# A change to a kernel

A Trainium2 kernel in Tile for eight cores. Each change is traced through the code before it is run; then its result is given, and at the end why.

## The inputs

From the reference program:

~~~python
D_MODEL = 1024
BATCH = 1
SEQ = 2048
DEPTH = 1
CHUNK = 64
D_MIX = D_MODEL
SWA_HEAD_DIM = 64
SWA_HEADS = (D_MIX // 2) // SWA_HEAD_DIM
SWA_KV_HEADS = 2
SWA_WIDTH = SWA_HEADS * SWA_HEAD_DIM
SWA_KV_WIDTH = SWA_KV_HEADS * SWA_HEAD_DIM
WINDOW = 128
WINDOW_CHUNKS = WINDOW // CHUNK
HGRN_HEAD_DIM = 128
HGRN_WIDTH = D_MIX - SWA_WIDTH
HGRN_HEADS = HGRN_WIDTH // HGRN_HEAD_DIM
IN_SIZES = (SWA_WIDTH, SWA_KV_WIDTH, SWA_KV_WIDTH,
            HGRN_WIDTH, HGRN_WIDTH, HGRN_WIDTH, HGRN_WIDTH)
D_IN = sum(IN_SIZES)
IN_SPLITS = [int(v) for v in np.cumsum(IN_SIZES)[:-1]]
MEM_LEN = 256
XATTN_HEADS = 4
XATTN_HEAD_DIM = D_MODEL // XATTN_HEADS
D_FF = ((8 * D_MODEL // 3 + 255) // 256) * 256
RMS_EPS = 1e-6
NEG_INF = -1e30
kernel_name = "hymba_swa_sink_hgrn2_xattn_layer"
_drawn_inputs = setup_float32
def setup_float32(seed: int = 0) -> dict:
    key = jax.random.key(0)
    ks = jax.random.split(key, 24)
    f32 = jnp.float32
    def nrm(k, shape, scale):
        return jax.random.normal(k, shape, f32) * scale
    def gain(k, shape):
        return 1.0 + 0.05 * jax.random.normal(k, shape, f32)
    return {
        "x": nrm(ks[0], (BATCH, SEQ, D_MODEL), 1.0),
        "mem": nrm(ks[1], (BATCH, MEM_LEN, D_MODEL), 1.0),
        "w_in": nrm(ks[2], (DEPTH, D_MODEL, D_IN), D_MODEL ** -0.5),
        "sinks": nrm(ks[3], (DEPTH, SWA_HEADS), 0.5),
        "hgrn_lb": nrm(ks[4], (DEPTH + 1, HGRN_WIDTH), 0.1),
        "hgrn_onorm": gain(ks[5], (DEPTH, HGRN_HEAD_DIM)),
        "w_out": nrm(ks[6], (DEPTH, D_MIX, D_MODEL), D_MIX ** -0.5),
        "g_mix_pre": gain(ks[7], (DEPTH, D_MODEL)),
        "g_mix_post": gain(ks[8], (DEPTH, D_MODEL)),
        "g_mem": gain(ks[9], (DEPTH, D_MODEL)),
        "g_x_pre": gain(ks[10], (DEPTH, D_MODEL)),
        "g_x_post": gain(ks[11], (DEPTH, D_MODEL)),
        "wq_x": nrm(ks[12], (DEPTH, D_MODEL, D_MODEL), D_MODEL ** -0.5),
        "wk_x": nrm(ks[13], (DEPTH, D_MODEL, D_MODEL), D_MODEL ** -0.5),
        "wv_x": nrm(ks[14], (DEPTH, D_MODEL, D_MODEL), D_MODEL ** -0.5),
        "wo_x": nrm(ks[15], (DEPTH, D_MODEL, D_MODEL), D_MODEL ** -0.5),
        "g_ffn_pre": gain(ks[16], (DEPTH, D_MODEL)),
        "g_ffn_post": gain(ks[17], (DEPTH, D_MODEL)),
        "w_gate": nrm(ks[18], (DEPTH, D_MODEL, D_FF), D_MODEL ** -0.5),
        "w_up": nrm(ks[19], (DEPTH, D_MODEL, D_FF), D_MODEL ** -0.5),
        "w_down": nrm(ks[20], (DEPTH, D_FF, D_MODEL), D_FF ** -0.5),
    }
def setup_float32(seed=0):
    import zlib
    import numpy as np
    out = dict(_drawn_inputs(seed))
    spreads = {}
    factors = {'sinks': 8.0, 'hgrn_lb': 5.468}
    for name, (base, spread) in spreads.items():
        noise = np.random.default_rng([zlib.crc32(name.encode()), seed]).standard_normal(out[name].shape)
        drawn = base * np.exp(spread * noise) if base else spread * noise
        out[name] = __import__('jax').numpy.asarray(drawn.astype(out[name].dtype))
    for name, factor in factors.items():
        out[name] = (out[name] * factor).astype(out[name].dtype)
    return out
def setup_inputs():
    return {k: jnp.asarray(v).astype(jnp.bfloat16) for k, v in setup_float32(0).items()}
~~~

## The kernel

This version passes the check below. Parts that the changes do not touch are left out, as marked.

~~~python
from concourse import mybir, bass
from concourse.masks import make_identity
from concourse.libnrt import PhysicalAddress
from concourse.replica_groups import get_dma_mask_from_physical, logical_to_physical_core_id
F32 = mybir.dt.float32
BF = mybir.dt.bfloat16
I32 = mybir.dt.int32
ALU = mybir.AluOpType
AF = mybir.ActivationFunctionType
AX = mybir.AxisListType
ET = mybir.EngineType
GROUPS = [list(range(8))]
EPS = 1e-6
NEG = -1e30
LNX = -2.772588722239781
QLN = -3.119162312519754
def input_shard_spec():
    return {
        "x": (None, ("core_a", "core_b", "hbm"), None),
        "mem": (None, "hbm", None),
        "wk_x": (None, None, ("core_a", "core_b")),
        "wv_x": (None, None, ("core_a", "core_b")),
        "wq_x": (None, None, ("core_a", "core_b")),
        "wo_x": (None, ("core_a", "core_b"), None),
    }
def kernel(tc, ins, outs):
    with tc.manual_schedule(engines={ET.PE, ET.Activation, ET.DVE, ET.SP}):
        layer(tc, ins, outs)
def layer(tc, ins, outs):
# ... lines 30 to 32 left out
    V, S, P, T = nc.vector, nc.scalar, nc.gpsimd, nc.tensor
    def bc(ap, n):
        return ap.unsqueeze(len(ap.shape)).to_broadcast(list(ap.shape) + [n])
    with (
        tc.sbuf_pool(name="const", bufs=1) as cst,
        tc.sbuf_pool(name="wts", bufs=8) as wp,
        tc.sbuf_pool(name="res", bufs=1) as res,
        tc.psum_pool(name="mm", bufs=4) as mmp,
        tc.psum_pool(name="bk", bufs=4) as bkp,
    ):
        def wtile(shape):
            return wp.tile(shape, BF, tag="w", name="w")
        def mm():
            return [mmp.tile([128, 512], F32, tag="mm", name="mm") for _ in range(2)]
        def col(ps, a0, a1):
            return ps[a0 // 512][:, a0 % 512:a0 % 512 + a1 - a0]
        def tps():
            return bkp.tile([128, 8, 128], BF, tag="bk", name="tp")
        def bank():
            return bkp.tile([128, 512], F32, tag="bk", name="bank")
        pid_p = nc.gpsimd.partition_id()
        pid_v = nc.vector.partition_id()
        ph1 = tc.sbuf_pool(name="ph1", bufs=1)
        a = ph1.__enter__()
        def kn(src):
            return src.rearrange("(k p) n -> p k n", p=128)
        w_in = kn(ins["w_in"][0])
        def load_w(src):
            w = wtile([128, 8, 512])
            ld = nc.sync.dma_start(out=w[:, :, 0:src.shape[2]], in_=src)
            return w, ld
        def hold(ld, trigger):
            tc.add_manual_dep(ld.ins, trigger.ins.name, mybir.DependencyInfo(mybir.DependencyClass.Sync, mybir.DependencyReason.DATA), reason="dma order")
        gst = cst.tile([8, 128], BF, name="gst")
        S.dma_start(out=gst[:], in_=ins["g_mix_pre"][0].rearrange("(k p) -> k p", p=128))
        S.preload_act_table_set("natural_log_exp_and_others")
        xt = res.tile([128, 2, 1024], BF, name="xt")
        for t in range(2):
            nc.sync.dma_start(out=xt[:, t, :], in_=ins["x"][0, t * 128:(t + 1) * 128, :])
        w_f = wtile([128, 8, 512])
        for c in (slice(0, 256), slice(256, 512)):
            nc.sync.dma_start(out=w_f[:, :, c], in_=w_in[:, :, 1280 + c.start:1280 + c.stop])
        gst2 = cst.tile([32, 128], BF, name="gst2")
        for i, nm in enumerate(["g_mem", "g_x_pre", "g_ffn_pre"]):
            nc.sync.dma_start(out=gst2[i * 8:(i + 1) * 8, :], in_=ins[nm][0].rearrange("(k p) -> k p", p=128))
        nc.sync.dma_start(out=gst2[24:32, :], in_=ins["hgrn_lb"].rearrange("l (h d) -> (l h) d", d=128))
        w_i, _ = load_w(w_in[:, :, 1792:2304])
        mem = a.tile([128, 1024], BF, name="mem", tag="mem")
        nc.sync.dma_start(out=mem[:], in_=ins["mem"][0])
        w_kv, _ = load_w(w_in[:, :, 512:768])
        w_qa, _ = load_w(w_in[:, :, 0:512])
        onm = cst.tile([128, 128], BF, name="onm")
        nc.sync.dma_start(out=onm[:], in_=ins["hgrn_onorm"].to_broadcast([128, 128]))
        snk = cst.tile([128, 4], BF, name="snk")
        for j in range(2):
            nc.sync.dma_start(out=snk[j * 64:(j + 1) * 64, :], in_=ins["sinks"].rearrange("a (t j) -> a j t", j=2)[:, j].to_broadcast([64, 4]))
        w_q, _ = load_w(w_in[:, :, 768:1280])
        wkv_x = wtile([128, 2, 8, 256])
        nc.sync.dma_start(out=wkv_x[:, 0], in_=kn(ins["wk_x"][0]))
        nc.sync.dma_start(out=wkv_x[:, 1], in_=kn(ins["wv_x"][0]))
        wqo_x = wtile([128, 2, 8, 256])
        wo_v = wqo_x[:, 1].rearrange("p k n -> p (k n)").rearrange("p (k n) -> p k n", k=2)
        ident = cst.tile([128, 128], BF, name="ident")
        make_identity(nc, ident[:])
        lnq = cst.tile([128, 1], F32, name="lnq")
        V.memset(lnq[:], QLN)
        warm = bkp.tile([128, 512], F32, tag="bk", name="warm")
        for i in range(17):
            T.matmul(warm[:, 0:128], lhsT=ident[:], rhs=ident[:], start=True, stop=True)
        epsc = cst.tile([128, 1], F32, name="epsc")
        V.memset(epsc[:], EPS)
        lnx = cst.tile([128, 1], F32, name="lnx")
        V.memset(lnx[:], LNX)
        zero = cst.tile([128, 1], F32, name="zero")
        V.memset(zero[:], 0.0)
        g_all = res.tile([128, 8, 1024], BF, name="g_all")
        h_all = res.tile([128, 8, 1024], BF, name="h_all")
        u_all = res.tile([128, 8, 512], BF, name="u_all")
        l_all = res.tile([128, 8, 4], F32, name="l_all")
        kv_all = res.tile([128, 8, 256], BF, name="kv_all")
        yT = res.tile([128, 8, 256], BF, name="yT")
        junk = res.tile([128, 1, 1024], BF, name="junk")
        junk2 = a.tile([128, 1024], BF, name="junk2", tag="E1")
        nhalf = cst.tile([128, 4], F32, name="nhalf")
        P.memset(nhalf[:], -0.5)
        def rstd(ms, n, eps=True):
            r = cst.tile([128, n], F32, name="rs", tag="rs%d" % n, bufs=4)
            if eps:
                v = cst.tile([128, n], F32, name="rv", tag="rv%d" % n, bufs=4)
                V.tensor_scalar(out=v[:], in0=ms, scalar1=EPS, scalar2=None, op0=ALU.add)
                ms = v[:]
            P.tensor_tensor(out=r[:], in0=ms, in1=nhalf[:, 0:n], op=ALU.pow)
            return r
        def rstd_act(ms, n, bias=None, eps=None):
            r = cst.tile([128, n], F32, name="ra", tag="ra%d" % n, bufs=4)
            S.activation(out=r[:], in_=ms, func=AF.Ln, bias=epsc[:] if eps is None else eps)
            S.activation(out=r[:], in_=r[:], func=AF.Exp, scale=-0.5, bias=zero[:] if bias is None else bias)
            return r
        def meansq(in_, eng=None):
            ms = cst.tile([128, 1], F32, name="ms", tag="ms", bufs=6)
            d = in_.shape[-1]
            if eng is V:
                V.scalar_tensor_tensor(out=junk2[:, 0:d], in0=in_, scalar=1.0 / 1024, in1=in_, op0=ALU.mult, op1=ALU.mult, accum_out=ms[:])
            else:
                S.activation(out=junk[:, 0, 0:d], in_=in_, func=AF.Square, scale=1.0 / 32, accum_out=ms[:])
            return ms
        with tc.collective(replica_groups=GROUPS, shared_outs=[g_all[:], h_all[:], u_all[:], l_all[:], kv_all[:]], sems=5) as cc:
            def gather(i, dst, src):
                inc = cc.remote_dma_broadcast_einops(dst, src, remote_sem=cc.sems[i], repeat="R p f -> S p R f")
                cc.wait_inc(cc.sems[i], inc, acquire=[dst])
                return cc.last_trigger
            mas, mvs = [], []
            for t in range(2):
                mv_ = meansq(xt[:, t, 512:1024], V)
                ve = cst.tile([128, 1], F32, name="ve", tag="rv1", bufs=4)
                V.tensor_scalar(out=ve[:], in0=mv_[:], scalar1=EPS, scalar2=None, op0=ALU.add)
                mvs.append(ve)
            gtp = bkp.tile([128, 40], BF, tag="bk", name="gtp")
            T.transpose(gtp[:, 0:8], gst[:], ident[0:8, 0:8])
            for i in range(11):
                T.matmul(warm[:, 0:128], lhsT=ident[:], rhs=ident[:], start=True, stop=True)
            gT = cst.tile([128, 40], BF, name="gT")
            gTf = cst.tile([128, 32], F32, name="gTf")
            g_mix, g_mem, g_x, g_ffn = (gT[:, i * 8:(i + 1) * 8] for i in range(4))
            uT = a.tile([128, 8, 256], BF, name="uT")
            def xin(t, xr):
                un = a.tile([128, 1024], BF, name="un", tag="un", bufs=2)
                for c in (slice(0, 512), slice(512, 1024)):
                    V.tensor_scalar(out=un[:, c], in0=xt[:, t, c], scalar1=xr[:], scalar2=None, op0=ALU.mult)
                return un
            def tr_split(src, n):
                tp = [tps(), tps()]
                for k in range(8):
                    T.transpose(tp[k >= n][:, k - n * (k >= n), :], src[:, k * 128:(k + 1) * 128], ident[:])
                return tp
            def scale_evac(dst, tp, n, g, gf):
                for c in (slice(0, 2), slice(2, n)):
                    V.tensor_tensor(out=dst[:, c], in0=tp[0][:, c], in1=bc(g[:, c], 128), op=ALU.mult)
                for k in range(n, 8):
                    S.mul(dst[:, k], tp[1][:, k - n], gf[:, k:k + 1])
            def warm_up(n):
                for i in range(n):
                    T.matmul(warm[:, 0:128], lhsT=ident[:], rhs=ident[:], start=True, stop=True)
            V.tensor_copy(out=gT[:, 0:8], in_=gtp[:, 0:8])
            V.tensor_copy(out=gTf[:, 0:8], in_=gtp[:, 0:8])
            xrs = [rstd_act(meansq(xt[:, t, 0:512])[:], 1, eps=mvs[t][:]) for t in range(2)]
            un = xin(0, xrs[0])
            tp = tr_split(un[:], 5)
            scale_evac(uT[:, :, 0:128], tp, 5, g_mix, gTf[:, 0:8])
            un = xin(1, xrs[1])
            warm_up(6)
            own = uT
            vio = cst.tile([128, 16], I32, name="vio")
            P.iota(vio[:], pattern=[[1, 16]], base=-7, channel_multiplier=0)
            vsel = cst.tile([128, 8], F32, name="vsel")
            P.tensor_copy(out=vsel[:], in_=vio[:, bass.ds(7 - pid_p, 8)])
            cio = a.tile([128, 8, 64], I32, name="cio", tag="un", bufs=2)
            for hf in range(2):
                P.iota(cio[hf * 64:(hf + 1) * 64], pattern=[[0, 8], [1, 64]], base=0, channel_multiplier=-1)
            rst = a.tile([128, 1024], BF, name="rst", tag="rst")
            P.memset(rst[:], 1.0)
            P.memset(rst[:].rearrange("p (h r) -> p h r", h=4)[:, :, 0:1], 0.0)
            def proj_T(w):
                ps = mm()
                for h in range(4):
                    for k in range(8):
                        T.matmul(col(ps, h * 256, (h + 1) * 256), lhsT=w[:, k, h * 128:(h + 1) * 128], rhs=own[:, k, :], start=k == 0, stop=k == 7)
                return ps
            def proj_N(w, ps, t):
                for k in range(8):
                    T.matmul(ps, lhsT=own[:, k, t * 128:(t + 1) * 128], rhs=w[:, k, :], start=k == 0, stop=k == 7)
            pf = mm()
            for t in range(2):
                for h in range(4):
                    if t == 0 and h == 2:
                        tp = tr_split(un[:], 5)
                        scale_evac(uT[:, :, 128:256], tp, 5, g_mix, gTf[:, 0:8])
                        gtp = bkp.tile([128, 40], BF, tag="bk", name="gtp")
                        T.transpose(gtp[:, 8:40], gst2[:], ident[0:32, 0:32])
                        V.tensor_copy(out=gT[:, 8:40], in_=gtp[:, 8:40])
                        V.tensor_copy(out=gTf[:, 8:32], in_=gtp[:, 8:32])
                    if t == 0 and h < 2:
                        if h == 0:
                            for i, k in enumerate((0, 1, 5, 6, 2, 3, 4, 7)):
                                for h_ in range(2):
                                    T.matmul(col(pf, h_ * 256, h_ * 256 + 128), lhsT=w_f[:, k, h_ * 128:(h_ + 1) * 128], rhs=own[:, k, 0:128], start=i == 0 and h_ == 0, stop=i == 7, skip_group_check=True)
                        continue
                    for k in range(8):
                        T.matmul(col(pf, h * 256 + t * 128, h * 256 + (t + 1) * 128), lhsT=w_f[:, k, h * 128:(h + 1) * 128], rhs=own[:, k, t * 128:(t + 1) * 128], start=k == 0, stop=k == 7)
            dl = cst.tile([128, 4], F32, name="dl")
            V.tensor_sub(out=dl[:], in0=gT[:, 32:36], in1=gT[:, 36:40])
            lb = cst.tile([128, 4], F32, name="lb")
            omlb = cst.tile([128, 4], F32, name="omlb")
            nomlb = cst.tile([128, 4], F32, name="nomlb")
            S.activation(out=lb[:], in_=dl[:], func=AF.Sigmoid)
            S.activation(out=omlb[:], in_=dl[:], func=AF.Sigmoid, scale=-1.0)
            V.tensor_scalar(out=nomlb[:], in0=omlb[:], scalar1=-1.0, scalar2=None, op0=ALU.mult)
            mlt = cst.tile([128, 8], F32, name="mlt")
            V.tensor_scalar(out=mlt[:], in0=vsel[:], scalar1=0.0, scalar2=None, op0=ALU.is_lt)
            eq0 = cst.tile([128, 1], F32, name="eq0")
            V.tensor_scalar(out=eq0[:], in0=vsel[:, 0:1], scalar1=0.0, scalar2=NEG, op0=ALU.is_equal, op1=ALU.mult)
            ones = cst.tile([128, 128], BF, name="ones")
            V.memset(ones[:], 1.0 / 64)
            mrow = cst.tile([128, 128], BF, name="mrow")
            V.tensor_scalar(out=mrow[:], in0=ones[:], scalar1=eq0[:], scalar2=None, op0=ALU.mult)
            cmask = cst.tile([128, 8, 64], I32, name="cmask")
            V.tensor_scalar(out=cmask[:], in0=cio[:], scalar1=0, scalar2=None, op0=ALU.is_ge)
            mms = meansq(mem[:], V)
            mr = rstd(mms[:], 1)
            mn = a.tile([128, 1024], BF, name="mn", tag="q4")
            V.tensor_scalar(out=mn[:], in0=mem[:], scalar1=mr[:], scalar2=None, op0=ALU.mult)
            sg = a.tile([128, 1024], F32, name="sg", tag="sg")
            for i in range(2):
                S.activation(out=sg[:, i * 512:(i + 1) * 512], in_=pf[i][:], func=AF.Sigmoid)
            S.preload_act_table_set("natural_log_exp_and_others")
            lf = a.tile([128, 1024], F32, name="lf", tag="lf")
            kf = a.tile([128, 1024], BF, name="kf", tag="kf")
            for h in range(4):
                c = slice(h * 256, (h + 1) * 256)
                S.activation(out=lf[:, c], in_=sg[:, c], func=AF.Ln, scale=omlb[:, h:h + 1], bias=lb[:, h:h + 1])
                P.tensor_scalar(out=kf[:, c], in0=sg[:, c], scalar1=nomlb[:, h:h + 1], scalar2=omlb[:, h:h + 1], op0=ALU.mult, op1=ALU.add)
            pi = mm()
            proj_N(w_i, pi[0][:], 0)
            proj_N(w_i, pi[1][:], 1)
            S.preload_act_table_set("exp_and_others")
            vh = a.tile([128, 2, 4, 128], BF, name="vh")
            for t in range(2):
                S.copy(vh[:, t].rearrange("p h v -> p (h v)"), pi[t][:])
            B = a.tile([128, 1024], F32, name="B", tag="sq")
            for c in (slice(0, 512), slice(512, 1024)):
                V.tensor_tensor_scan(out=B[:, c], data0=rst[:, c], data1=lf[:, c], initial=0.0, op0=ALU.mult, op1=ALU.add)
            B4 = B[:].rearrange("p (h c r) -> p h c r", h=4, c=4)
            Bc = B[:].rearrange("p (c r) -> p c r", r=64)
            lt = a.tile([128, 4], F32, name="lt")
            V.tensor_copy(out=lt[:], in_=B4[:, :, 3, 63])
            gather(0, l_all[:], lt[:])
            Bd = a.tile([128, 1024], F32, name="Bd", tag="lf")
            V.tensor_tensor(out=Bd[:].rearrange("p (c r) -> p c r", r=64), in0=Bc, in1=Bc[:, :, 31:32].to_broadcast([128, 16, 64]), op=ALU.subtract)
            ar = a.tile([128, 3, 4, 4], F32, name="ar")
            er = a.tile([128, 4, 16], F32, name="er")
            st = a.tile([128, 4, 4], F32, name="st")
            V.memset(st[:, :, 0:1], 0.0)
            V.tensor_copy(out=st[:, :, 1:4], in_=B4[:, :, 0:3, 63])
            V.tensor_sub(out=ar[:, 0], in0=B4[:, :, :, 63], in1=B4[:, :, :, 31])
            V.tensor_sub(out=ar[:, 1], in0=B4[:, :, :, 31], in1=st[:])
            V.tensor_sub(out=ar[:, 2], in0=B4[:, :, :, 63], in1=st[:])
            def c16(t):
                return t[:].rearrange("p (c r) -> p c r", r=64)
            kv = a.tile([128, 6, 128], BF, name="kv")
            kT = kv[:].rearrange("p t d -> p (t d)")
            pkv = mm()
            for k in range(8):
                T.matmul(pkv[0][:, 0:256], lhsT=w_kv[:, k, 0:128], rhs=own[:, k, :], start=k == 0, stop=k == 7)
            S.copy(kv[:, 1:3].rearrange("p t d -> p (t d)"), pkv[0][:, 0:256])
            for kt in range(2):
                for k in range(8):
                    T.matmul(pkv[1][:, kt * 128:(kt + 1) * 128], lhsT=own[:, k, (1 - kt) * 128:(2 - kt) * 128], rhs=w_kv[:, k, 128:256], start=k == 0, stop=k == 7)
            E2 = a.tile([128, 1024], BF, name="E2", tag="E2")
            S.activation(out=E2[:], in_=Bd[:], func=AF.Exp, scale=-1.0)
            S.copy(kv[:, 3:5].rearrange("p t d -> p (t d)"), pkv[1][:, 0:256])
            kv_trig = gather(4, kv_all[:], kv[:, 2:4].rearrange("p t d -> p (t d)"))
            hold(nc.sync.dma_start(out=wqo_x[:, 0], in_=kn(ins["wq_x"][0])), kv_trig)
            hold(nc.sync.dma_start(out=wo_v, in_=kn(ins["wo_x"][0])), kv_trig)
            S.activation(out=er[:, 0:3].rearrange("p a (h c) -> p a h c", c=4), in_=ar[:], func=AF.Exp)
            S.activation(out=er[:, 3].rearrange("p (h c) -> p h c", c=4), in_=st[:], func=AF.Exp)
            k2 = a.tile([128, 1024], BF, name="k2")
            V.tensor_tensor(out=k2[:], in0=kf[:], in1=E2[:], op=ALU.mult)
            k3 = a.tile([128, 1024], BF, name="k3")
            k3i = P.tensor_tensor(out=c16(k3), in0=c16(k2), in1=bc(er[:, 0, :], 64), op=ALU.mult)
            lm = a.tile([128, 8, 4], F32, name="lm")
            P.tensor_tensor(out=lm[:], in0=l_all[:], in1=bc(mlt[:], 4), op=ALU.mult)
            cs = a.tile([128, 7, 4], F32, name="cs")
            P.memset(cs[:, 6, :], 0.0)
            for j in range(5, -1, -1):
                P.tensor_tensor(out=cs[:, j, :], in0=cs[:, j + 1, :], in1=lm[:, j + 1, :], op=ALU.add)
            wj = a.tile([128, 7, 4], F32, name="wj")
            dg = a.tile([128, 4, 7, 128], BF, name="dg")
            pqa = mm()
            def qa(h):
                for k in range(8):
                    T.matmul(col(pqa, h * 256, (h + 1) * 256), lhsT=w_qa[:, k, h * 128:(h + 1) * 128], rhs=own[:, k, :], start=k == 0, stop=k == 7)
            q2 = a.tile([128, 2, 4, 2, 64], BF, name="q2")
            def q2_ev(j):
                for par in range(2):
                    o = q2[j * 64:(j + 1) * 64, :, :, par, :]
                    i_ = pqa[j][par * 64:(par + 1) * 64, :].rearrange("p (t c q) -> p t c q", t=2, c=4)
                    if par == 0:
                        S.mul(o, i_, 0.125)
                    else:
                        V.tensor_scalar(out=o, in0=i_, scalar1=0.125, scalar2=None, op0=ALU.mult)
# ... lines 323 to 325 left out
            E1 = a.tile([128, 1024], BF, name="E1", tag="E1")
# ... lines 327 to 329 left out
            onh = cst.tile([128, 128], BF, name="onh")
            V.tensor_scalar(out=onh[:], in0=onm[:], scalar1=0.5, scalar2=None, op0=ALU.mult)
            nsnk = cst.tile([128, 4], F32, name="nsnk")
# ... lines 333 to 339 left out
            mT = a.tile([128, 8, 128], BF, name="mT")
            scale_evac(mT, tpm, 4, g_mem, gTf[:, 8:16])
            k3m = a.tile([128, 4, 2, 128], BF, name="k3m")
# ... lines 343 to 352 left out
            for c in range(4):
                t_ = a.tile([128, 4, 256], BF, name="pc%d" % c, tag="pc%d" % (c % 2)) if c < 2 else pc[c - 2]
                if c < 2:
                    P.memset(t_[:, :, 192:256] if c % 2 == 0 else t_[:, :, 0:64], 0.0)
                pc.append(t_)
            st_s = {}
            def swa_scores(c):
# ... lines 360 to 372 left out
            def swa_red(c):
                nm = a.tile([128, 4], F32, name="nm", bufs=4)
                for j in range(2):
                    V.tensor_reduce(out=nm[:, j * 2:j * 2 + 2], in_=st_s[c][j], axis=AX.X, op=ALU.max, negate=True)
                V.tensor_tensor(out=nm[:], in0=nm[:], in1=nsnk[:], op=ALU.min)
                es = a.tile([128, 4], F32, name="es", bufs=4)
                V.tensor_sub(out=es[:], in0=nm[:], in1=nsnk[:])
                st_s[c] = (st_s[c], nm, es)
            def swa_exp(c):
                off = 64 * (c % 2)
                sc, nm, es = st_s[c]
                sm = a.tile([128, 4], F32, name="sm", bufs=4)
                for t in range(4):
                    S.activation(out=pc[c][:, t, off:off + 192], in_=sc[t // 2][:, t % 2], func=AF.Exp, bias=nm[:, t:t + 1], accum_out=sm[:, t:t + 1])
                S.activation(out=es[:], in_=es[:], func=AF.Exp)
                st_s[c] = (sm, es)
            def swa_norm(c):
                off = 64 * (c % 2)
                sm, es = st_s[c]
                V.tensor_tensor(out=sm[:], in0=sm[:], in1=es[:], op=ALU.add)
                V.reciprocal(sm[:], sm[:])
                for t in range(4):
                    V.tensor_scalar(out=pc[c][:, t, off:off + 192], in0=pc[c][:, t, off:off + 192], scalar1=sm[:, t:t + 1], scalar2=None, op0=ALU.mult)
            def cpy(eng, out, in_):
                if eng == "ACT":
                    S.copy(out, in_)
                else:
                    V.tensor_copy(out=out, in_=in_)
            def swa_tr(c):
                tp = tps()
                for kt in range(2):
                    for t in range(4):
                        T.transpose(tp[:, kt * 4 + t, :], pc[c][:, t, kt * 128:(kt + 1) * 128], ident[:])
                st_s[c] = tp
            def swa_pT(c):
                pT = a.tile([128, 8, 128], BF, name="pT", tag="pT", bufs=2)
                V.tensor_copy(out=pT[:], in_=st_s[c][:])
                st_s[c] = pT
            def swa_pv(c):
                pT = st_s[c]
                po = st_s[c] = bank()
                for j in range(2):
                    for kt in range(2):
                        T.matmul(po[j * 64:(j + 1) * 64, 0:256], lhsT=kv[:, 5 - c // 2 - kt, j * 64:(j + 1) * 64], rhs=pT[:, kt * 4 + 2 * j:kt * 4 + 2 * j + 2, :], start=kt == 0, stop=kt == 1)
            def swa_yT(c, eng):
                cpy(eng, yT[:, 0:4, c * 64:(c + 1) * 64], st_s[c][:, 0:256].rearrange("p (t q) -> p t q", t=4))
            def qproj(ps, h):
                for k in range(8):
                    T.matmul(col(ps, h * 256, (h + 1) * 256), lhsT=w_q[:, k, h * 128:(h + 1) * 128], rhs=own[:, k, :], start=k == 0, stop=k == 7)
            Sl = a.tile([128, 3, 4, 128], BF, name="Sl")
            ue = a.tile([128, 4, 128], BF, name="ue")
            pkcs = {}
            def local_mm(c):
                pkc = pkcs[c] = bank()
                b = (c % 2) * 64
                for h in range(4):
                    T.matmul(pkc[:, h * 128:(h + 1) * 128], lhsT=k3m[b:b + 64, h, c // 2, :], rhs=vh[b:b + 64, c // 2, h, :], start=h == 0, stop=c == 0, skip_group_check=True)
            def local_dec(c):
                for h in range(4):
                    T.matmul(pkcs[c][:, h * 128:(h + 1) * 128], lhsT=der[:, h, c - 1, :], rhs=Sl[:, c - 1, h, :], start=False, stop=True, skip_group_check=True)
            def local_ev(c, eng):
                cpy(eng, (Sl[:, c] if c < 3 else ue[:]).rearrange("p h v -> p (h v)"), pkcs[c][:])
            c0, c1, c2_, c3 = 2, 3, 0, 1
            pq = mm()
            kvT = a.tile([128, 2, 2, 128], BF, name="kvT")
            th = a.tile([128, 1024], F32, name="th", tag="sg")
            qs = a.tile([128, 1024], BF, name="qs", tag="rst")
            q1 = a.tile([128, 1024], BF, name="q1")
            q4 = a.tile([128, 4, 5, 64], BF, name="q4", tag="q4")
            P.memset(q4[:, :, 0:4:3, :], 0.0)
            qB = a.tile([128, 1024], BF, name="qB")
            wqT = a.tile([128, 2, 8, 128], BF, name="wqT", tag="lf")
            gh = a.tile([128, 2048], BF, name="gh")
            der = a.tile([128, 4, 3, 128], BF, name="der", tag="sq")
            AT = a.tile([128, 8, 128], BF, name="AT", tag="mem")
            P.memset(AT[:].rearrange("p a q -> p (a q)"), 0.0)
            Si = a.tile([128, 512], BF, name="Si")
            R = (1, 0)
            yhs, pos, ys, bx, orrs = {}, {}, {}, {}, {}
            hs = (slice(0, 512), slice(512, 1024))
            def kv_x(i):
                if "pk" not in bx:
                    bx["pk"] = mmp.tile([128, 512], F32, tag="mm", name="pk")
                for dt in range(2):
                    o = bx["pk"][:, (i * 2 + dt) * 128:(i * 2 + dt + 1) * 128]
                    for k in range(8):
                        T.matmul(o, lhsT=wkv_x[:, i, k, dt * 128:(dt + 1) * 128], rhs=mT[:, k, :], start=k == 0, stop=k == 7)
            def halo():
                for o, c in ((0, 0), (5, 128)):
                    V.tensor_copy(out=kv[:, o, :], in_=kv_all[:, bass.ds((pid_v + 7) % 8, 1), c:c + 128].rearrange("p a d -> p (a d)"))
            def tanh_q(i):
                S.activation(out=th[:, hs[i]], in_=pq[i][:], func=AF.Tanh, scale=0.5)
            def qsilu(i):
                V.scalar_tensor_tensor(out=qs[:, hs[i]], in0=th[:, hs[i]], scalar=1.0, in1=pq[i][:], op0=ALU.add, op1=ALU.mult)
            def q1_():
                V.tensor_tensor(out=q1[:], in0=qs[:], in1=E1[:], op=ALU.mult)
            def wq_tr(dt):
                tp = bx["wq", dt] = tps() if dt == 1 else mmp.tile([128, 8, 128], BF, tag="mm", name="tpw")
                for k in range(8):
                    T.transpose(tp[:, k, :], wqo_x[:, 0, k, dt * 128:(dt + 1) * 128], ident[:])
            def wj_():
                S.activation(out=wj[:], in_=cs[:], func=AF.Exp)
                P.tensor_tensor(out=wj[:], in0=wj[:], in1=bc(mlt[:, 0:7], 4), op=ALU.mult)
            def dg_():
                for h in range(4):
                    P.tensor_tensor(out=dg[:, h], in0=ident[:].unsqueeze(1).to_broadcast([128, 7, 128]), in1=bc(wj[:, :, h], 128), op=ALU.mult)
            def der_():
                hold(P.tensor_tensor(out=der[:], in0=ident[:].unsqueeze(1).unsqueeze(1).to_broadcast([128, 4, 3, 128]),
                                     in1=er[:, 2].rearrange("p (h c) -> p h c", c=4)[:, :, 1:4].unsqueeze(3).to_broadcast([128, 4, 3, 128]), op=ALU.mult), k3i)
            def hc(t):
                return t[:].rearrange("p (h c r) -> p h c r", h=4, c=4)
            def sc_(i, c):
                n = c.stop - c.start
                return er[:, i, :].rearrange("p (h c) -> p h c", c=4)[:, :, c].unsqueeze(3).to_broadcast([128, 4, n, 64])
            def q4_():
                for c in (slice(1, 3), slice(3, 4)):
                    P.tensor_tensor(out=q4[:, :, c] if c.start == 1 else q4[:, :, 4:5], in0=hc(q1)[:, :, c], in1=sc_(1, c), op=ALU.mult)
                P.tensor_tensor(out=hc(qB)[:, :, 0:1], in0=hc(q1)[:, :, 0:1], in1=sc_(1, slice(0, 1)), op=ALU.mult)
                for c in (slice(1, 3), slice(3, 4)):
                    P.tensor_tensor(out=hc(qB)[:, :, c], in0=q4[:, :, c] if c.start == 1 else q4[:, :, 4:5], in1=sc_(3, c), op=ALU.mult)
            def h_mm():
                bx["ph"] = ph = mm()
                for hf in range(2):
                    for dt in range(2):
                        T.matmul(ph[hf][:], lhsT=kvT[:, 1, dt, :], rhs=wo_v[:, dt, hs[hf]], start=dt == 0, stop=dt == 1)
            def h_ev(hf, eng):
                cpy(eng, gh[:, 1024 + hf * 512:1536 + hf * 512], bx["ph"][hf][:])
            def g_mm():
                for k in range(8):
                    for dt in range(2):
                        T.matmul(col(bx["ph"], k * 128, (k + 1) * 128), lhsT=wqT[:, dt, k, :], rhs=kvT[:, 0, dt, :], start=dt == 0, stop=dt == 1)
            def g_ev(i):
                pg = bx["ph"]
                if i == 0:
                    V.tensor_tensor(out=gh[:, 0:512].rearrange("p (k m) -> p k m", k=4), in0=pg[0][:].rearrange("p (k m) -> p k m", k=4), in1=bc(g_x[:, 0:4], 128), op=ALU.mult)
                else:
                    for k in range(4, 8):
                        S.mul(gh[:, k * 128:(k + 1) * 128], col(pg, k * 128, (k + 1) * 128), gTf[:, 16 + k:17 + k])
                bx["g", i] = True
                if ("g", 1 - i) in bx:
                    gather(2, g_all[:], gh[:, 0:1024])
                    bx["h_trig"] = gather(3, h_all[:], gh[:, 1024:2048])
            gpost = cst.tile([128, 4, 1024], BF, name="gpost")
            def u_send():
                trig = gather(1, u_all[:], ue[:].rearrange("p h v -> p (h v)"))
                for i, nm in enumerate(["g_mix_post", "g_x_post", "g_ffn_post", "g_ffn_pre"]):
                    ld = nc.sync.dma_start(out=gpost[:, i, :], in_=ins[nm].to_broadcast([128, 1024]))
                    if i == 0:
                        hold(ld, trig)
            def gate_mm(t, ks):
                if "pgt" not in bx:
                    bx["pgt"] = mm()
                for k in ks:
                    T.matmul(bx["pgt"][t][:], lhsT=own[:, k, R[t] * 128:(R[t] + 1) * 128], rhs=w_g[:, k, :], start=k == 0, stop=k == 7)
            def tgate(t):
                if "tg" not in bx:
                    bx["tg"] = a.tile([128, 1024], F32, name="tg", tag="sq")
                S.activation(out=bx["tg"][:, hs[t]], in_=bx["pgt"][t][:], func=AF.Tanh, scale=0.5)
            def gate(t):
                if "gg" not in bx:
                    bx["gg"] = a.tile([128, 8, 128], BF, name="gg", tag="E2")
                    bx["sgg"] = a.tile([128, 1024], BF, name="sgg", tag="E1")
                V.scalar_tensor_tensor(out=bx["sgg"][:, hs[t]], in0=bx["tg"][:, hs[t]], scalar=1.0, in1=bx["pgt"][t][:], op0=ALU.add, op1=ALU.mult)
            def gnorm(t):
                P.tensor_tensor(out=bx["gg"][:, t * 4:t * 4 + 4], in0=bx["sgg"][:, hs[t]].rearrange("p (a v) -> p a v", a=4), in1=onh[:].unsqueeze(1).to_broadcast([128, 4, 128]), op=ALU.mult)
            def intra():
                pA = bx["pA"] = bank()
                A4 = pA[:].rearrange("p (t h q) -> p t h q", t=2, h=4)
                for t in range(2):
                    for h in range(4):
                        for c2 in range(2):
                            b = h * 256 + t * 128 + c2 * 64
                            T.matmul(A4[c2 * 64:(c2 + 1) * 64, t, h, :], lhsT=k2[:, b:b + 64], rhs=q1[:, b:b + 64], start=True, stop=True)
            def intra_ev():
                pA = bx["pA"]
                for c2 in range(2):
                    sl = slice(c2 * 64, (c2 + 1) * 64)
                    V.copy_predicated(AT[sl, :, c2 * 64:(c2 + 1) * 64], cmask[sl], pA[sl, :].rearrange("p (a q) -> p a q", a=8))
            def psi_():
                psi = bx["ph"][0]
                for h in range(4):
                    for j in range(7):
                        T.matmul(psi[:, h * 128:(h + 1) * 128], lhsT=dg[:, h, j, :], rhs=u_all[:, j, h * 128:(h + 1) * 128], start=j == 0, stop=j == 6)
            def rec_own(t):
                po = pos[t] = bank()
                for h in range(4):
                    o = po[:, h * 128:(h + 1) * 128]
                    T.matmul(o, lhsT=AT[:, R[t] * 4 + h, :], rhs=vh[:, R[t], h, :], start=h == 0, stop=False, skip_group_check=True)
                    for c in ((1,), (2, 3))[R[t]]:
                        b = (0, 0, 2, 3)[c] * 64
                        T.matmul(o, lhsT=q4[:, h].rearrange("p c r -> p (c r)")[:, b:b + 128], rhs=Sl[:, c - 1, h, :], start=False, stop=False, skip_group_check=True)
            def rec_in(t):
                for h in range(4):
                    T.matmul(pos[t][:, h * 128:(h + 1) * 128], lhsT=qB[:, h * 256 + R[t] * 128:h * 256 + (R[t] + 1) * 128], rhs=Si[:, h * 128:(h + 1) * 128], start=False, stop=True, skip_group_check=True)
            def rec_norm(t):
                po = pos[t]
                oms = a.tile([128, 4], F32, name="oms", bufs=2)
                for h in range(4):
                    S.activation(out=junk[:, 0, 0:128], in_=po[:, h * 128:(h + 1) * 128], func=AF.Square, scale=128.0 ** -0.5, accum_out=oms[:, h:h + 1])
                orr = rstd_act(oms[:], 4)
                return orr
            def rec_out(t, orr):
                po = pos[t]
                yh = yhs[t] = a.tile([128, 4, 128], BF, name="yh", tag="un", bufs=2)
                for h in range(4):
                    V.scalar_tensor_tensor(out=yh[:, h, :], in0=po[:, h * 128:(h + 1) * 128], scalar=orr[:, h:h + 1], in1=bx["gg"][:, t * 4 + h, :], op0=ALU.mult, op1=ALU.mult)
            def yh_tr(t):
                tp = bx["yh", t] = tps()
                for h in range(4):
                    T.transpose(tp[:, h, :], yhs[t][:, h, :], ident[:])
            def yh_ev(t):
                V.tensor_copy(out=yT[:, 4:8, R[t] * 128:(R[t] + 1) * 128], in_=bx["yh", t][:, 0:4, :])
            def ysum(t, hf):
                return (bx["ph"][1 - t] if t == hf else bx["pgt"][t])
            def wout_swa(t, hf):
                for k in range(4):
                    T.matmul(ysum(t, hf)[:], lhsT=yT[:, k, R[t] * 128:(R[t] + 1) * 128], rhs=wo1[:, k, hs[hf]], start=k == 0, stop=False)
            def wout(t, hf):
                for k in range(4):
                    T.matmul(ysum(t, hf)[:], lhsT=yT[:, 4 + k, R[t] * 128:(R[t] + 1) * 128], rhs=wo2[:, k, hs[hf]], start=False, stop=k == 3)
            def rn(t):
                orrs[t] = rec_norm(t)
            der_()
            qproj(pq, 0)
            qproj(pq, 1)
            swa_scores(c0)
            swa_red(c0)
            swa_scores(c1)
            kv_x(0)
            wj_()
            swa_red(c1)
            kv_x(1)
            halo()
            qproj(pq, 2)
            qproj(pq, 3)
            dg_()
            tanh_q(0)
            qsilu(0)
            swa_exp(c0)
            cpy("DVE", kvT[:].rearrange("p a b m -> p (a b m)"), bx["pk"][:])
            local_mm(0)
            local_mm(1)
            swa_norm(c0)
            swa_exp(c1)
            tanh_q(1)
            wq_tr(0)
            wq_tr(1)
            local_ev(0, "ACT")
            swa_tr(c0)
            local_dec(1)
            swa_norm(c1)
            qsilu(1)
            cpy("ACT", wqT[:, 0], bx["wq", 0][:])
            swa_pT(c0)
            swa_tr(c1)
            swa_pT(c1)
            local_ev(1, "ACT")
            cpy("ACT", wqT[:, 1], bx["wq", 1][:])
            h_mm()
            swa_pv(c1)
            swa_pv(c0)
            swa_yT(c1, "DVE")
            local_mm(2)
            local_mm(3)
            local_dec(2)
            gate_mm(0, range(0, 2))
            local_ev(2, "ACT")
            swa_yT(c0, "DVE")
            gate_mm(1, range(0, 2))
            local_dec(3)
            gate_mm(1, range(2, 4))
            swa_scores(c2_)
            local_ev(3, "ACT")
            h_ev(1, "DVE")
            swa_scores(c3)
            gate_mm(0, range(2, 4))
            q1_()
            u_send()
            swa_red(c2_)
            swa_red(c3)
            q4_()
            h_ev(0, "ACT")
            g_mm()
            gate_mm(1, range(4, 6))
            gate_mm(0, range(4, 6))
            swa_exp(c2_)
            swa_exp(c3)
            g_ev(0)
            gate_mm(0, range(6, 8))
            intra()
            gate_mm(1, range(6, 8))
            swa_norm(c2_)
            tgate(1)
            swa_tr(c2_)
            psi_()
            intra_ev()
            tgate(0)
            swa_norm(c3)
            gate(0)
            swa_tr(c3)
            S.preload_act_table_set("natural_log_exp_and_others")
            cpy("ACT", Si[:], bx["ph"][0][:])
            g_ev(1)
            swa_pT(c3)
            swa_pT(c2_)
            rec_own(0)
            rec_in(0)
            rn(0)
            wout_swa(0, 1)
            gnorm(0)
            rec_own(1)
            swa_pv(c3)
            swa_pv(c2_)
            wout_swa(0, 0)
            gate(1)
            swa_yT(c2_, "ACT")
            rec_in(1)
            rec_out(0, orrs[0])
            gnorm(1)
            yh_tr(0)
            yh_ev(0)
            swa_yT(c3, "ACT")
            wout_swa(1, 0)
            rn(1)
            wout(0, 0)
            rec_out(1, orrs[1])
            wout(0, 1)
            for t in range(2):
                ys[t] = [ysum(t, 0), ysum(t, 1)]
        ph1.__exit__(None, None, None)
        with tc.sbuf_pool(name="ph2", bufs=1, reuse_waits="tile") as b2:
            h1 = b2.tile([128, 2, 1024], BF, name="h1")
            h2 = b2.tile([128, 2, 1024], BF, name="h2")
            def sq_lo(y):
                m = b2.tile([128, 2], F32, name="m2", bufs=8)
                v = b2.tile([128, 1], F32, name="v2", bufs=8)
                S.activation(out=junk[:, 0, 0:512], in_=y, func=AF.Square, scale=1.0 / 32, accum_out=m[:, 0:1])
                S.activation(out=v[:], in_=m[:, 0:1], func=AF.Identity, bias=epsc[:])
                return m, v
            def sq_hi(mv, y, bias=None):
                m, v = mv
                S.activation(out=junk[:, 0, 0:y.shape[-1]], in_=y, func=AF.Square, scale=1.0 / 32, accum_out=m[:, 1:2])
                return rstd_act(m[:, 1:2], 1, bias=bias, eps=v[:])
            lo, hi = slice(0, 512), slice(512, 1024)
            half = {}
            def post_sq(key, y, hf):
                if hf == 0:
                    half[key] = [sq_lo(y[0][:])]
                else:
                    half[key].append(sq_hi(half[key][0], y[1][:]))
            def post_g(key, y, gi, hf):
                g = b2.tile([128, 512], BF, name="yg", bufs=4)
                V.tensor_tensor(out=g[:], in0=y[hf][:], in1=gpost[:, gi, (lo, hi)[hf]], op=ALU.mult)
                half[key, hf] = g
            def post_lo_h(key, xin, hout):
                V.scalar_tensor_tensor(out=hout[:, lo], in0=half[key, 0][:], scalar=half[key][1][:], in1=xin[:, lo], op0=ALU.mult, op1=ALU.add)
            def post_mul(key):
                S.mul(half[key, 1][:], half[key, 1][:], half[key][1][:])
            def post_hi_h(key, xin, hout):
                V.tensor_tensor(out=hout[:, hi], in0=half[key, 1][:], in1=xin[:, hi], op=ALU.add)
            junkv = b2.tile([128, 512], BF, name="junkv")
            def sq_v(in_):
                m = b2.tile([128, 1], F32, name="mv", bufs=8)
                V.scalar_tensor_tensor(out=junkv[:], in0=in_, scalar=1.0 / 1024, in1=in_, op0=ALU.mult, op1=ALU.mult, accum_out=m[:])
                return m
            def halves():
                return [bkp.tile([128, 4, 128], BF, tag="bk", name="tph") for _ in range(2)]
            u2s, r2s, sps, pes = {}, {}, {}, {}
            def xs(t, i, ks):
                if t not in sps:
                    sps[t] = mm()[::-1] if t == 0 else mm()
                for k in ks:
                    T.matmul(sps[t][i][:], lhsT=u2s[t][:, k, :], rhs=g_all[:, i * 4:(i + 1) * 4, k * 128:(k + 1) * 128], start=k == 0, stop=k == 7)
            soft = {}
            def xmax(t, i):
                sc2 = r2s[t]
                s2 = sps[t][i][:].rearrange("p (h m) -> p h m", h=2)
                if i == 0:
                    pes[t] = b2.tile([128, 4, 256], BF, name="pe", bufs=2)
                nb = b2.tile([128, 2], F32, name="nb", bufs=8)
                V.tensor_reduce(out=nb[:], in_=s2, axis=AX.X, op=ALU.max, negate=True)
                V.tensor_scalar(out=nb[:], in0=nb[:], scalar1=sc2[:], scalar2=None, op0=ALU.mult)
                soft[t, i] = nb
            def xexp(t, i):
                sc2, nb, pe = r2s[t], soft[t, i], pes[t]
                s2 = sps[t][i][:].rearrange("p (h m) -> p h m", h=2)
                sm = b2.tile([128, 2], F32, name="sm2", bufs=8)
                for h in range(2):
                    S.activation(out=pe[:, i * 2 + h, :], in_=s2[:, h, :], func=AF.Exp, scale=sc2[:], bias=nb[:, h:h + 1], accum_out=sm[:, h:h + 1])
                soft[t, i] = sm
            def xnorm(t, i):
                pe, sm = pes[t], soft[t, i]
                V.reciprocal(sm[:], sm[:])
                for h in range(2):
                    V.tensor_scalar(out=pe[:, i * 2 + h, :], in0=pe[:, i * 2 + h, :], scalar1=sm[:, h:h + 1], scalar2=None, op0=ALU.mult)
            yo = {}
            def xo(t, hf, ks):
                if t not in yo:
                    yo[t] = mm()[::-1] if t == 0 else mm()
                for k in ks:
                    T.matmul(yo[t][hf][:], lhsT=cx["pT", t][:, k, :], rhs=h_all[:, k, hf * 512:(hf + 1) * 512], start=k == 0, stop=k == 7)
            u3T = b2.tile([128, 8, 256], BF, name="u3T")
            hT = b2.tile([128, 22, 256], BF, name="hT")
            wg, wu = kn(ins["w_gate"][0]), kn(ins["w_up"][0])
            ws = []
            for f in range(11):
                w = wtile([128, 2, 8, 256])
                for g, src in enumerate((wg, wu)):
                    ld = nc.sync.dma_start(out=w[:, g], in_=src[:, :, f * 256:(f + 1) * 256])
                    if f == 0:
                        hold(ld, bx["h_trig"])
                ws.append(w)
            hns = {}
            def up(f, ps, rows, gs=(0, 1)):
                for g in gs:
                    for i in range(2):
                        for k in range(8):
                            T.matmul(ps[g][:, i * 256 + rows.start:i * 256 + rows.stop], lhsT=ws[f][:, g, k, i * 128:(i + 1) * 128], rhs=u3T[:, k, rows], start=k == 0, stop=k == 7)
            def act(f, ps):
                sl = b2.tile([128, 512], BF, name="sl", bufs=2)
                S.activation(out=sl[:], in_=ps[0][:], func=AF.Silu)
                V.tensor_tensor(out=hT[:, 2 * f:2 * f + 2, :].rearrange("p a r -> p (a r)"), in0=ps[1][:], in1=sl[:], op=ALU.mult)
            cx = {}
            def trh(key, src, i):
                if i == 0:
                    cx[key] = halves()
                for k in range(4):
                    T.transpose(cx[key][i][:, k, :], src[:, (i * 4 + k) * 128:(i * 4 + k + 1) * 128], ident[:])
            def ev(key, dst, i):
                if i == 0:
                    V.tensor_copy(out=dst[:, 0:4, :], in_=cx[key][0][:])
                else:
                    S.copy(dst[:, 4:8, :], cx[key][1][:])
            def xq(t, i):
                if i == 0:
                    u2s[t] = b2.tile([128, 8, 128], BF, name="u2", bufs=2)
                trh(("xq", t), h1[:, t, :], i)
            def xp(t, i):
                trh(("xp", t), pes[t][:].rearrange("p h m -> p (h m)"), i)
            def xp_ev(t, i):
                if i == 0:
                    cx["pT", t] = b2.tile([128, 8, 128], BF, name="pT2", bufs=2)
                ev(("xp", t), cx["pT", t], i)
            def x_lo(t):
                cx["xl", t] = sq_lo(h1[:, t, hi])
            def x_v(t):
                cx["xv", t] = sq_v(h1[:, t, lo])
            def x_r(t):
                r2s[t] = rstd_act(cx["xv", t][:], 1, bias=lnx[:], eps=cx["xl", t][1][:])
            def f_lo(t):
                cx["fl", t] = sq_lo(h2[:, t, lo])
            def f_v(t):
                cx["fv", t] = sq_v(h2[:, t, hi])
            def f_g(t, c):
                if t not in hns:
                    hns[t] = b2.tile([128, 1024], BF, name="hn", bufs=2)
                V.tensor_tensor(out=hns[t][:, c], in0=h2[:, t, c], in1=gpost[:, 3, c], op=ALU.mult)
            def f_r(t):
                cx["fr", t] = rstd_act(cx["fv", t][:], 1, eps=cx["fl", t][1][:])
            def f_s(t, c):
                V.tensor_scalar(out=hns[t][:, c], in0=hns[t][:, c], scalar1=cx["fr", t][:], scalar2=None, op0=ALU.mult)
            def u3(t, i):
                trh(("u3", t), hns[t], i)
            def u3_ev(t, i):
                ev(("u3", t), u3T[:, :, t * 128:(t + 1) * 128], i)
            first = {}
            def up_t(f, g, t):
                if f not in first:
                    first[f] = [bank(), bank()] if f == 2 else mm()
                up(f, first[f], slice(t * 128, (t + 1) * 128), [g])
# ... lines 843 to 848 left out
            post_mul(0)
            post_lo_h(0, xt[:, R[0], :], h1[:, 0, :])
            wout_swa(1, 1)
            x_v(0)
            wout(1, 0)
            xq(0, 0)
            post_hi_h(0, xt[:, R[0], :], h1[:, 0, :])
            ev(("xq", 0), u2s[0], 0)
            wout(1, 1)
# ... lines 858 to 863 left out
            xs(0, 0, range(4))
            post_lo_h(1, xt[:, R[1], :], h1[:, 1, :])
            xs(0, 0, range(4, 6))
            xs(0, 0, range(6, 8))
# ... lines 868 to 870 left out
            post_mul(1)
            post_hi_h(1, xt[:, R[1], :], h1[:, 1, :])
            xq(1, 0)
            x_r(0)
# ... lines 875 to 976 left out
            for f in range(6):
                n = 4 if f < 5 else 2
                w = wtile([128, 4, 1024])
                nc.sync.dma_start(out=w[:, 0:n], in_=wd[:, f * 4:f * 4 + n, :])
                wds.append(w)
            lands = [[(g_all, h_all)[t][:, r, :] for r in range(1, 8)] for t in range(2)]
            with tc.collective(replica_groups=GROUPS, shared_outs=[g_all[:], h_all[:]], sems=14) as cc:
                for t in range(2):
# ... lines 985 to 991 left out
                    else:
# ... lines 993 to 995 left out
                        for i, c in enumerate(c3):
# ... lines 997 to 1001 left out
                            elif i == 1:
                                m1 = b2.tile([128, 1], F32, name="m1")
                                S.activation(out=junk[:, 0, 0:w_], in_=y[1][:, 0:w_], func=AF.Square, scale=1.0 / 32, accum_out=m1[:])
                                S.activation(out=mv[1][:], in_=m1[:], func=AF.Identity, bias=mv[1][:])
                            if i < 2:
                                g0 = b2.tile([128, 512], BF, name="yg", bufs=4)
                                V.tensor_tensor(out=g0[:, 0:w_], in0=y[i][:, 0:w_], in1=gpost[:, 2, c], op=ALU.mult)
                                gs.append(g0)
                    fin = b2.tile([128, 1024], BF, name="fin", bufs=2)
                    if t == 0:
# ... lines 1012 to 1014 left out
                    else:
                        r = sq_hi(mv, y[2][:, 0:256])
                        g2 = b2.tile([128, 512], BF, name="yg", bufs=4)
                        V.tensor_tensor(out=g2[:, 0:256], in0=y[2][:, 0:256], in1=gpost[:, 2, c3[2]], op=ALU.mult)
                        S.mul(gs[0][:], gs[0][:], r[:])
                        V.scalar_tensor_tensor(out=fin[:, c3[1]], in0=gs[1][:, 0:256], scalar=r[:], in1=h2[:, t, c3[1]], op0=ALU.mult, op1=ALU.add)
                        V.scalar_tensor_tensor(out=fin[:, c3[2]], in0=g2[:, 0:256], scalar=r[:], in1=h2[:, t, c3[2]], op0=ALU.mult, op1=ALU.add)
                        V.tensor_tensor(out=fin[:, c3[0]], in0=gs[0][:], in1=h2[:, t, c3[0]], op=ALU.add)
                    for arm in tc.SwitchCoreId([ET.Pool, ET.SP, ET.Activation], n=128):
                        rank = arm.logical % 8
# ... lines 1025 to 1041 left out
~~~

## The check

Each version is built for the chip and then run in the instruction-level simulator with its race detector on. The run must end, and the outputs must be finite and agree with the reference within bounds. A version can fail by a data race, a semaphore race, a deadlock, NaN or inf, wrong values, a read of memory that it has not written, or a refusal by the build. The simulator fills memory that was never written with NaN and refuses most reads of bytes that still belong to an earlier tile. Tile gives a tile its slot at its first write; tiles of one tag take their slots in the order in which the code first writes them, while other ready work may be reordered; a deadlock over slots is found when the kernel is built.

## Change 1, to the kernel above

~~~diff
--- before.py
+++ after.py
@@ -149,7 +149,7 @@
                 mvs.append(ve)
             gtp = bkp.tile([128, 40], BF, tag="bk", name="gtp")
             T.transpose(gtp[:, 0:8], gst[:], ident[0:8, 0:8])
-            for i in range(11):
+            for i in range(4):
                 T.matmul(warm[:, 0:128], lhsT=ident[:], rhs=ident[:], start=True, stop=True)
             gT = cst.tile([128, 40], BF, name="gT")
             gTf = cst.tile([128, 32], F32, name="gTf")
@@ -175,12 +175,17 @@
                     T.matmul(warm[:, 0:128], lhsT=ident[:], rhs=ident[:], start=True, stop=True)
             V.tensor_copy(out=gT[:, 0:8], in_=gtp[:, 0:8])
             V.tensor_copy(out=gTf[:, 0:8], in_=gtp[:, 0:8])
-            xrs = [rstd_act(meansq(xt[:, t, 0:512])[:], 1, eps=mvs[t][:]) for t in range(2)]
+            xrs = []
+            for t in range(2):
+                ma = meansq(xt[:, t, 0:512])
+                r = cst.tile([128, 1], F32, name="rs", tag="rs1", bufs=4)
+                P.tensor_scalar(out=r[:], in0=ma[:], scalar1=mvs[t][:], scalar2=-0.5, op0=ALU.add, op1=ALU.pow)
+                xrs.append(r)
             un = xin(0, xrs[0])
             tp = tr_split(un[:], 5)
             scale_evac(uT[:, :, 0:128], tp, 5, g_mix, gTf[:, 0:8])
             un = xin(1, xrs[1])
-            warm_up(6)
+            warm_up(3)
             own = uT
             vio = cst.tile([128, 16], I32, name="vio")
             P.iota(vio[:], pattern=[[1, 16]], base=-7, channel_multiplier=0)
~~~

### Trace

1. Hunks.
 - Hunk 1: the loop after the gains transpose goes from 11 to 4 matmuls into `warm[:, 0:128]` (tag "bk", 4 slots).
 - Hunk 2a: `xrs` no longer comes from `rstd_act` (Ln, then Exp, tag "ra1"). Each trip takes `ma = meansq(...)`, draws `r` from `cst` under tag "rs1" with `bufs=4`, and issues one GpSimd `tensor_scalar` with add then pow.
 - Hunk 2b: `warm_up(6)` becomes `warm_up(3)`.

2. Does anything count on the removed matmuls? Each is `start=True, stop=True` into the same columns of `warm`; no printed line reads `warm`, and no explicit wait counts them. Tile generates the waits. Seven and three writes go; 17 + 4 + 3 remain. `ident` is still written by `make_identity` first. Closed.

3. Do the "bk" slots still turn over? First writes go `warm`, `gtp`, then two `tps()` from `tr_split(un[:], 5)`: four tiles, four slots. The second `tr_split`, at `t == 0 and h == 2`, needs a fifth and a sixth. `warm` has its last access in `warm_up(3)`, before it on the PE queue. `gtp` is freed after the two DVE copies, which precede `xin(0)`. The next `gtp` needs a seventh slot, freed when the first `tp` is evacuated by `scale_evac`. None of these sits behind a reader of the new tile, so the order is as before.

4. Value check. `meansq(xt[:, t, 512:1024], V)` accumulates x²/1024 over the high half, and `ve` adds EPS. `meansq(xt[:, t, 0:512])` squares with scale 1/32, again x²/1024. The new line forms `(ma + ve) ** -0.5` = (mean + 1e-6)^-0.5. The old one formed `exp(-0.5 * Ln(ma + ve))`, with `bias` falling to `zero`. The same number, and the base is positive, so the pow cannot give NaN.

5. Is the operand set legal on GpSimd? `r`, `ma` and `ve` are all [128,1] F32 in SBUF, so the ban on GpSimd touching PSUM, which the Trainium skill states, is not met. `scalar1` is a per-partition pointer and `scalar2` an immediate. GpSimd already runs a two-operation `tensor_scalar` for `kf` (pointers, mult and add) and pow in `tensor_tensor` for `rstd`. The exact pairing of pointer and immediate with add and pow is not printed elsewhere, and the Trainium skill does not say whether GpSimd's `tensor_scalar` takes pow. No printed rule refuses it; this remains a residual doubt.

6. Are all bytes written before being read? `ma` is written by the Square's `accum_out` on ScalarE; `mvs[t]` holds `ve`, written by the DVE `tensor_scalar`. Both writers are traced before the GpSimd instruction. `xin` then reads `xr[:]` as a pointer on DVE. These are cross-engine edges on tracked tiles, so Tile sets the semaphores. Partition p reads only partition p, so no core reads another core's output.

7. Slots for [128,1] tiles. "rs1": r0, r1, then `mr` from `rstd(mms[:], 1)`: three printed draws of four slots, same shape and dtype as `rstd`'s. "ms": mv0, mv1, ma0, ma1, `mms` = five of six, unchanged. "rv1": ve0, ve1, then `rstd`'s `v`: three of four. "ra1" loses two draws, and later users merely start at other slots. The pool gains no visible tag, so no space sum arises.

8. Can GpSimd now form a cycle, since DVE waits for it? r0 needs Square 0 and ve0; r1 needs Square 1 and ve1. The Squares need `xt` by DMA, and the ve writes precede `xin(0)` on DVE. GpSimd is outside the `manual_schedule` set, so its ready work may move. The dangerous neighbour is `cio`, under tag "un" with two slots: un0, un1, cio. Could its iota sit ahead of r1? Then un1 would wait for r1 behind it. But tiles of one tag are first written in code order: `cio` follows un1, whose first write reads r1. So r1 must be placed before that iota. `make_identity` and the `nhalf` memset need none of this. Acyclic.

9. ScalarE neighbours: with Ln and Exp gone, Square 0 and Square 1 run back to back. Both write `junk`, whose contents are not consumed, into different `accum_out` tiles. The next ScalarE work, `S.mul` in `scale_evac`, waits for PE and `gTf`. Later Ln and Exp calls follow their own preload. `epsc` and `zero` stay in use by other calls.

10. Weighing: no race, slot cycle, uninitialised read or numeric change follows. The riskiest new access is `xin` reading `r` from GpSimd while `cio` waits on "un"; first-write order and the tracked dependence of un1 on r1 close it. The pow operand form leaves a small chance of refusal. The forecast is a pass.

Verdict before the run: it passes the check (chance of passing: 83 in 100).

### Result

The version was refused by the build.

~~~text
AssertionError: tensor_scalar on nc.gpsimd: op0=add and op1=pow must each be one of bypass, add, subtract, mult, max, min, is_equal, is_gt, is_ge, is_le, is_lt, the Pool engine's TENSOR_SCALAR op set (neuron-cc: NCC_IXCG966 "Instruction engine check failed (Pool)"; a bit-vector op pair is a Vector-engine-only form there, NCC_IBIR766). not_equal and the bit-vector ops run on nc.vector.tensor_scalar; divide, pow, mod and abs_max on neither engine's tensor_scalar
~~~

## Trying a fix

The message refuses a GpSimd `tensor_scalar` with op0=add and op1=pow: both must be in the listed Pool set, and pow is not. The only printed line with that pair is change 1's `P.tensor_scalar(out=r[:], in0=ma[:], scalar1=mvs[t][:], scalar2=-0.5, op0=ALU.add, op1=ALU.pow)`, the form step 5 doubted. The add is listed; pow is on neither engine's `tensor_scalar`, so moving the line to DVE would not help. The repair must form (ma + ve)^-0.5 without that form. `rstd` already takes pow through `P.tensor_tensor` with `nhalf`, and `cs` adds through it. The `kf` line, the other printed `P.tensor_scalar`, uses mult and add, both listed.

~~~diff
--- before.py
+++ after.py
@@ -180,5 +180,6 @@
                 ma = meansq(xt[:, t, 0:512])
                 r = cst.tile([128, 1], F32, name="rs", tag="rs1", bufs=4)
-                P.tensor_scalar(out=r[:], in0=ma[:], scalar1=mvs[t][:], scalar2=-0.5, op0=ALU.add, op1=ALU.pow)
+                P.tensor_tensor(out=r[:], in0=ma[:], in1=mvs[t][:], op=ALU.add)
+                P.tensor_tensor(out=r[:], in0=r[:], in1=nhalf[:, 0:1], op=ALU.pow)
                 xrs.append(r)
             un = xin(0, xrs[0])
~~~

Both instructions use GpSimd forms already in the kernel, on [128,1] F32 tiles in SBUF; `nhalf` holds -0.5 before them. The pow reads the sum in place, as `wj` is rewritten in place, and each partition reads only itself. No tile or slot is added, and r still precedes un1 and `cio`. The remaining risk is that the build stopped before scheduling, so an ordering fault or one around the first table preload could have been hidden. That weighs little. Chance of passing: 88 in 100.

The patched version passed the check.

The run confirms that the add and the power, as two GpSimd `tensor_tensor` instructions, build and pass, and that no second fault was hidden; the patched version was not run on a chip. The patch cures the fault for the check and keeps the change's intent, both warm-up cuts included. It gives up only the fusion into one instruction and adds no order beyond the sum before its power. No other printed line needs mending.

## Why change 1 failed

What decides is the build's rule that each of `op0` and `op1` of a GpSimd `tensor_scalar` must belong to that instruction's own operation set; it comes from the message. Before the change these lines were protected because `rstd_act` formed the power by an `Ln` and an `Exp` on ScalarE. The shapes, memories and the pointer operand are not what the build objects to.

On a chip. The build refuses this version, so no program exists and nothing reaches a chip.

The trace in hindsight. Step 5 went wrong. It asked the right question, whether GpSimd's `tensor_scalar` takes pow, and then let it go with "No printed rule refuses it; this remains a residual doubt". Its support was two separate facts about two instructions: `kf` pairs mult with add in a `tensor_scalar`, and `rstd` takes pow in a `tensor_tensor`. An operation allowed in one instruction says nothing of another.

The printed code held a strong hint. `rstd` adds EPS with a `V.tensor_scalar` and then takes the power in a second instruction, against `nhalf`, a tile filled with -0.5 by `P.memset`. A constant tile for an exponent is needless if `tensor_scalar` accepts pow with an immediate. The hint does not prove the rule, which only the message states; it should have lowered the 83.

Step 10 repeated the doubt as "a small chance of refusal". The value check of step 4 and the order of step 8 hold for the patched version too, which passed.

To carry over. When a change puts a `tensor_scalar` on GpSimd, check each of `op0` and `op1` against that instruction's own operation set; pow accepted by `tensor_tensor` there does not carry over.
